# A change to a kernel

A Trainium2 kernel in Tile. Each change is traced through the code before it is run; then its result is given, and at the end why.

## The inputs

From the reference program:

~~~python
D_MODEL = 2048
BATCH = 1
SEQ = 512
DEPTH = 1
CHUNK = 64
Q_BLOCK = 128
HEAD_DIM = 64
N_HEADS_DIFF = D_MODEL // (4 * HEAD_DIM)
N_HEADS_SB = D_MODEL // (4 * HEAD_DIM)
N_HEADS_CH = D_MODEL // (4 * HEAD_DIM)
DIFF_WIDTH = N_HEADS_DIFF * 2 * HEAD_DIM
SB_WIDTH = N_HEADS_SB * HEAD_DIM
CH_WIDTH = N_HEADS_CH * HEAD_DIM
MIX_WIDTH = DIFF_WIDTH + SB_WIDTH + CH_WIDTH
QKV_WIDTH = 3 * MIX_WIDTH
LEFT_CHUNKS = 8
BAND = (LEFT_CHUNKS + 1) * CHUNK
MAX_REL = 128
N_REL = (CHUNK - 1) + MAX_REL + 1
D_FF = 5632
CONV_WIDTH = 3
NORM_EPS = 1e-6
SUBLN_EPS = 1e-5
kernel_name = 'hybrid_chunk_causal_diff_sb_band_encoder'
_drawn_inputs = setup_inputs
def setup_inputs(seed: int = 0) -> dict:
    key = jax.random.key(seed)
    ks = jax.random.split(key, 20)
    def nrm(k, shape, scale):
        return jax.random.normal(k, shape, jnp.float32) * scale
    def gain(k, shape):
        return 1.0 + nrm(k, shape, 0.05)
    return {
        'x': nrm(ks[0], (BATCH, SEQ, D_MODEL), 1.0),
        'attn_norm': gain(ks[1], (DEPTH, D_MODEL)),
        'w_qkv': nrm(ks[2], (DEPTH, D_MODEL, QKV_WIDTH), D_MODEL ** -0.5),
        'lambda_q1': nrm(ks[3], (DEPTH, HEAD_DIM), 0.1),
        'lambda_k1': nrm(ks[4], (DEPTH, HEAD_DIM), 0.1),
        'lambda_q2': nrm(ks[5], (DEPTH, HEAD_DIM), 0.1),
        'lambda_k2': nrm(ks[6], (DEPTH, HEAD_DIM), 0.1),
        'diff_subln': gain(ks[7], (DEPTH, 2 * HEAD_DIM)),
        'sb_norm': gain(ks[8], (DEPTH, N_HEADS_SB, HEAD_DIM)),
        'rel_bias': nrm(ks[9], (DEPTH, N_HEADS_CH, N_REL), 0.2),
        'ch_norm': gain(ks[10], (DEPTH, N_HEADS_CH, HEAD_DIM)),
        'w_o': nrm(ks[11], (DEPTH, MIX_WIDTH, D_MODEL), MIX_WIDTH ** -0.5),
        'ffn_norm': gain(ks[12], (DEPTH, D_MODEL)),
        'w_gate': nrm(ks[13], (DEPTH, D_MODEL, D_FF), D_MODEL ** -0.5),
        'w_up': nrm(ks[14], (DEPTH, D_MODEL, D_FF), D_MODEL ** -0.5),
        'conv_w': nrm(ks[15], (DEPTH, CONV_WIDTH, D_FF), CONV_WIDTH ** -0.5),
        'conv_b': nrm(ks[16], (DEPTH, D_FF), 0.02),
        'w_down': nrm(ks[17], (DEPTH, D_FF, D_MODEL), D_FF ** -0.5),
        'final_norm': gain(ks[18], (D_MODEL,)),
    }
def setup_inputs(seed=0):
    import zlib
    import numpy as np
    out = dict(_drawn_inputs(seed))
    spreads = {}
    factors = {'lambda_q1': 4.379,
     'lambda_k1': 3.175,
     'lambda_q2': 64.0,
     'sb_norm': 2.939,
     'ch_norm': 2.73,
     'conv_b': 6.856,
     'diff_subln': 4.242,
     'ffn_norm': 3.115}
    for name, (base, spread) in spreads.items():
        noise = np.random.default_rng([zlib.crc32(name.encode()), seed]).standard_normal(out[name].shape)
        drawn = base * np.exp(spread * noise) if base else spread * noise
        out[name] = jnp.asarray(drawn.astype(out[name].dtype))
    for name, factor in factors.items():
        out[name] = (out[name] * factor).astype(out[name].dtype)
    return out
~~~

## The kernel

This version passes the check below. Parts that the changes do not touch are left out, as marked.

~~~python
from contextlib import ExitStack
import concourse.bass as bass
import concourse.tile as tile
from concourse import mybir
from concourse.masks import make_identity
from concourse._compat import with_exitstack
F32 = mybir.dt.float32
F32R = mybir.dt.float32r
AF = mybir.ActivationFunctionType
ALU = mybir.AluOpType
PSUM = bass.MemoryType.PSUM
DRAM = bass.MemoryType.DRAM
P = 128
S = 512
D = 2048
KT = D // P
NB = S // P
HD = 64
NFT = 44
CH = 4
NCH = NFT // CH
NSEV = 40
NEG = -3.0e38
FAR = -(2.0**127)
SB_WAIT = 28
WARM = 22
NORM_EPS = 1e-6
SUBLN_EPS = 1e-5
LAM_INIT = 0.2
WID = [512, 384, 256, 128]
OFF = [128, 640, 1024, 0]
TRI = 1280
PAD = 128
C_AN, C_FN, C_LN, C_CB, C_CW, C_SUB, C_SB, C_CH, C_END = 0, 16, 32, 48, 92, 224, 225, 229, 233
@with_exitstack
def trunk(ctx, tc, xT, wqkv, wo, wo15, wgu, wd, par, lam4, rel, out):
    nc = tc.nc
    sync, act, dve, pool, pe = nc.sync, nc.scalar, nc.vector, nc.gpsimd, nc.tensor
    ctx.enter_context(tc.manual_schedule(engines={mybir.EngineType.PE}))
    const = ctx.enter_context(tc.tile_pool(name="const", bufs=1))
    wraw = ctx.enter_context(tc.tile_pool(name="wraw", bufs=2))
    wspl = ctx.enter_context(tc.tile_pool(name="wspl", bufs=3))
    big = ctx.enter_context(tc.tile_pool(name="big", bufs=1))
    dram = ctx.enter_context(tc.tile_pool(name="dram", bufs=1, space=DRAM))
    ps_acc = ctx.enter_context(tc.tile_pool(name="ps_acc", bufs=4, space=PSUM))
    ps_att = ctx.enter_context(tc.tile_pool(name="ps_att", bufs=4, space=PSUM))
    def split(hi, lo, src):
        a = act.copy(out=hi, in_=src)
        d = dve.tensor_tensor(out=lo, in0=src, in1=hi.bitcast(F32), op=ALU.subtract)
        return a.ins, d.ins
    def mm3(o, l, r, start, stop, on=False):
        for i, (x, y) in enumerate(((0, 1), (1, 0), (0, 0))):
            pe.matmul(o, l[x], r[y], start=start and i == 0, stop=stop and i == 2, skip_group_check=on)
    def load_unit(src, to=None):
        raw = wraw.tile([P, 2048], F32, tag="raw", name="raw")
        sync.dma_start(raw, src)
        halves = []
        for h in range(2):
            if to is None:
                wh = wspl.tile([P, 1024], F32R, tag="wh", name="wh")
                wl = wspl.tile([P, 1024], F32R, tag="wl", name="wl")
# ... lines 62 to 66 left out
    def acc_bank(name="acc"):
        return ps_acc.tile([P, S], F32, tag="acc", name=name)
    def att_bank(name="att"):
        return ps_att.tile([P, S], F32, tag="att", name=name)
    def rsqrt(dst, ssq, n, eps, tmp, key, bufs=6, tag="t2", direct=False):
        w = ssq.shape[-1]
        v, y = [tmp.tile([P, S], F32, tag=tag, name=f"{name}_{key}", bufs=bufs)[:, 0:w] for name in "vy"]
# ... lines 74 to 78 left out
        act.activation(y, y, AF.Exp, scale=-0.5)
        q = tmp.tile([P, S], F32, tag=tag, name=f"q_{key}", bufs=bufs)[:, 0:w]
        act.activation(q, y, AF.Square)
        dve.scalar_tensor_tensor(out=q, in0=q, scalar=-0.5, in1=v, op0=ALU.mult, op1=ALU.mult)
        dst = q if dst is None else dst
        dve.scalar_tensor_tensor(out=dst, in0=q, scalar=1.5, in1=y, op0=ALU.add, op1=ALU.mult)
        return dst
    epsilon = const.tile([P, 1], F32, name="epsilon")
    pool.memset(epsilon, NORM_EPS)
    pt = const.tile([P, C_END], F32, name="pt")
    act.dma_start(pt, par)
    act.preload_act_table_set("natural_log_exp_and_others")
    y_dram = dram.tile([P, KT, S], F32, name="y_dram")
    x_dram = dram.tile([P, KT, S], F32, name="x_dram")
    ab_dram = dram.tile([P, 2, NSEV, S // 2], F32, name="ab_dram")
    t_dram = dram.tile([P, 4, NSEV // 2, S // 2], F32, name="t_dram")
    a_dram = dram.tile([P, NFT - NSEV, S], F32, name="a_dram")
# ... lines 96 to 100 left out
    s_dram = {key: dram.tile([P, 2048], F32, name="s_dram%d_%d_%d" % key) for key in s_parts}
    c_dram = dram.tile([P, NB, D], F32, name="c_dram")
    b_dram = dram.tile([P, KT // 2, 4, S // 2], F32, name="b_dram")
    def feature_tiles(tag, name, dtype=F32R):
        pairs = [big.tile([P, 2, S], dtype, tag=f"{tag}{j}", name=f"{name}{j}") for j in range(KT // 2)]
        return [t[:, i, :] for t in pairs for i in range(2)]
    hh, hl = feature_tiles("bh", "hh"), feature_tiles("bl", "hl")
    rs1 = const.tile([P, S], F32, tag="rs", name="rs1")
    rs1c = const.tile([P, NB], F32, name="rs1c")
    nlam = const.tile([P, 1], F32, name="nlam")
    subg = const.tile([P, 1], F32, name="subg")
    ident = const.tile([P, P], F32, name="ident")
    ones_r = const.tile([P, P], F32R, name="ones_r")
    ones = ones_r.bitcast(F32)
    pair1 = const.tile([P, P], F32R, name="pair1")
    def part(h, k):
        return h[0][k], h[1][k]
    h1 = (hh, hl)
    def project_T(halves, h, dst, ks=range(KT), first=0, last=KT - 1):
        for k in ks:
            wh, wl = halves[k // 8]
            c = (k % 8) * P
            mm3(dst, (wh[:, c : c + P], wl[:, c : c + P]), part(h, k), k == first, k == last)
    parted = []
    def start_up(tmp, places, load_next):
        units = [[], []]
        xs = []
        def load_w(u, h, piece=0, pieces=1):
            if h == piece == 0:
                raw[0] = wraw.tile([P, 2048], F32, tag="raw", name="raw")
            if piece == 0:
                wh = wspl.tile([P, 1024], F32R, tag="wh", name="wh")
                wl = wspl.tile([P, 1024], F32R, tag="wl", name="wl")
                units[u].append((wh, wl))
            wh, wl = units[u][h]
            n = 1024 // pieces
            src, dst = slice(h * 1024 + piece * n, h * 1024 + (piece + 1) * n), slice(piece * n, (piece + 1) * n)
            sync.dma_start(raw[0][:, src], wqkv[u, :, src])
            split(wh[:, dst], wl[:, dst], raw[0][:, src])
        def split_x(j, i):
            k = 2 * j + i
            gain = pt[:, C_AN + k : C_AN + k + 1]
            act.activation(hh[k], xs[j][:, i, :], AF.Copy, scale=gain)
            parted[:] = [
                dve.scalar_tensor_tensor(
                    out=hl[k], in0=xs[j][:, i, :], scalar=gain, in1=hh[k].bitcast(F32), op0=ALU.mult, op1=ALU.subtract
                ).ins
            ]
        raw = [None]
        ssum = tmp.tile([P, S], F32, tag="t2", name="ssum")
        for j in range(KT // 2):
            pool_, tag = places[j]
            xs.append(pool_.tile([P, 2, S], F32, tag=tag, name="xin"))
            if j == 0:
                for i in range(2):
                    sync.dma_start(xs[j][:, i, :], xT[:, i, :])
                    split_x(j, i)
                    load_w(0, 0, i, 4)
                for i in (2, 3):
                    load_w(0, 0, i, 4)
            else:
                sync.dma_start(xs[j], xT[:, 2 * j : 2 * j + 2, :])
                for i in range(2):
                    split_x(j, i)
                if j % 2 == 0:
                    load_w(j // 4, j // 2 % 2)
        load_next()
        for j in range(KT // 2):
            act.activation(xs[j], xs[j], AF.Square)
            if j > 0:
                dve.tensor_tensor(out=xs[0], in0=xs[0], in1=xs[j], op=ALU.add)
        dve.tensor_tensor(out=ssum, in0=xs[0][:, 0, :], in1=xs[0][:, 1, :], op=ALU.add)
        return units, ssum
    def input_scale(tmp, ssum):
        ssq = att_bank("ssq1")
        pe.matmul(ssq, ones, ssum, start=True, stop=True)
        rsqrt(rs1, ssq, D, NORM_EPS, tmp, "n1")
    def input_scale_columns():
        tr = att_bank("tr1")
        for i in range(NB):
            pe.transpose(out=tr[:, i * P : (i + 1) * P], in_=rs1[:, i * P : (i + 1) * P], identity=ident)
        dve.tensor_copy(rs1c, tr.rearrange("p (i t) -> p i t", t=P)[:, :, 0])
    def constants(tmp, khigh):
        make_identity(nc, ident)
        pool.memset(pair1.bitcast(F32), 0.0)
        pool.memset(pair1[0:HD, 0:HD].bitcast(F32), 1.0)
        pool.memset(pair1[HD:P, HD:P].bitcast(F32), 1.0)
        pool.memset(khigh[0][HD:P].bitcast(F32), 0.0)
        pool.memset(khigh[1][0:HD].bitcast(F32), 0.0)
        dist = tmp.tile([P, S], F32, tag="bias", name="dist", bufs=2)
        pool.iota(dist.bitcast(mybir.dt.int32), pattern=[[-1, S]], base=384, channel_multiplier=1)
        with tc.issue_after(parted[0]):
            dve.tensor_copy(dist, dist.bitcast(mybir.dt.int32))
        dve.scalar_tensor_tensor(out=dist, in0=dist, scalar=-1.0, in1=dist, op0=ALU.mult, op1=ALU.min)
        dve.memset(dist[0:HD, S - HD : S], NEG)
        scr = tmp.tile([P, S], F32, tag="t2", name="scr")
        lam_in = scr[:, 0 : 4 * HD].rearrange("p (a b) -> p a b", b=HD)
        lam_t = scr[:, 4 * HD : 6 * HD].rearrange("p (a b) -> p a b", b=HD)
        lam_s = scr[:, 6 * HD : 6 * HD + 2]
        sync.dma_start(scr[:, 0 : 4 * HD], lam4.partition_broadcast(P))
        dve.tensor_tensor(out=lam_t, in0=lam_in[:, 0::2, :], in1=lam_in[:, 1::2, :], op=ALU.mult)
        dve.tensor_reduce(out=lam_s, in_=lam_t, op=ALU.add, axis=mybir.AxisListType.X)
        act.activation(lam_s, lam_s, AF.Exp)
        dve.tensor_tensor(out=nlam, in0=lam_s[:, 1:2], in1=lam_s[:, 0:1], op=ALU.subtract)
        dve.tensor_scalar(out=nlam, in0=nlam, scalar1=-LAM_INIT, scalar2=None, op0=ALU.add)
        dve.tensor_scalar(out=subg, in0=pt[:, C_SUB : C_SUB + 1], scalar1=1.0 - LAM_INIT, scalar2=None, op0=ALU.mult)
        return dist
    y1 = [None, None]
    with ExitStack() as actx:
        qk = actx.enter_context(tc.tile_pool(name="qk", bufs=2))
        vp = actx.enter_context(tc.tile_pool(name="vp", bufs=4))
        tmp = actx.enter_context(tc.tile_pool(name="tmp", bufs=6))
        f5 = actx.enter_context(tc.tile_pool(name="f5", bufs=4))
        r10 = actx.enter_context(tc.tile_pool(name="r10", bufs=2))
        sm = actx.enter_context(tc.tile_pool(name="sm", bufs=3))
        LO, HI = slice(0, HD), slice(HD, P)
        khp = actx.enter_context(tc.tile_pool(name="khp", bufs=1))
        khigh = [khp.tile([P, S], F32R, tag=f"kh{c}", name=f"kh{c}") for c in range(2)]
        def values_unit(m, s, banks, halves):
            for kk in range(8):
                k = 8 * s + kk
                wh, wl = halves[kk // 4]
                c = (kk % 4) * 256
                for i in range(NB):
                    t = slice(i * P, (i + 1) * P)
                    mm3(
                        banks[i // 2][:, (i % 2) * 256 : (i % 2) * 256 + 256],
                        (hh[k][:, t], hl[k][:, t]),
                        (wh[:, c : c + 256], wl[:, c : c + 256]),
                        k == 0 and i % 2 == 0,
                        k == KT - 1 and i % 2 == 1,
                    )
                    if i % 2:
                        yield
        def values_out(m, banks):
            vs = []
            for g in range(2):
                if m < 4:
                    v = vp.tile([P, 2, NB, P], F32R, tag="v", name="v")
                    vs.append((v[:, 0], v[:, 1]))
                else:
                    v = vp.tile([P, NB, 5 * HD], F32R, tag="v", name="vv")
                    pool.memset(v[:, :, 2 * HD : 3 * HD].bitcast(F32), 0.0)
                    vs.append(v)
            for i in range(NB):
                r = rs1c[:, i : i + 1]
                for g in range(2):
                    o = (i % 2) * 256 + g * P
                    b = banks[i // 2][:, o : o + P]
                    if m < 4:
                        parts = [(vs[g][0][:, i, :], vs[g][1][:, i, :], b)]
                    else:
                        v = vs[g][:, i, :]
                        parts = [
                            (v[:, 3 * HD : 4 * HD], v[:, 4 * HD : 5 * HD], b[:, LO]),
                            (v[:, HD : 2 * HD], v[:, 0:HD], b[:, HI]),
                        ]
                    for vh, vl, b in parts:
                        act.activation(vh, b, AF.Copy, scale=r)
                        dve.scalar_tensor_tensor(
                            out=vl, in0=b, scalar=r, in1=vh.bitcast(F32), op0=ALU.mult, op1=ALU.subtract
                        )
            return vs
        def project_head(n, nxt):
            u = HEADS_AT + 2 * n
            q_bank, k_bank = acc_bank("q"), acc_bank("k")
            for j, bank in enumerate((q_bank, k_bank)):
                halves = nxt()
                for k in range(KT):
                    project_T(halves, h1, bank, (k,))
                    yield
                f = tmp.tile([P, S], F32, tag="t2", name="f")
                scale = HD**-0.5 if j == 0 else 1.0
                dve.scalar_tensor_tensor(out=f, in0=bank, scalar=scale, in1=rs1, op0=ALU.mult, op1=ALU.mult)
                a0 = qk.tile([P, S], F32R, tag=f"a0{j}", name=f"a0{j}")
                a1 = qk.tile([P, S], F32R, tag=f"a1{j}", name=f"a1{j}")
                if j == 0:
                    act.copy(out=a0[LO], in_=f[LO])
                    act.copy(out=a1[HI], in_=f[HI])
                    h0, h1_ = a0[LO], a1[HI]
                    l0, l1 = a0[HI], a1[LO]
                    qs = (a0, a1)
                else:
                    kh = khigh
                    act.copy(out=kh[0][LO], in_=f[LO])
                    act.copy(out=kh[1][HI], in_=f[HI])
                    h0, h1_ = kh[0][LO], kh[1][HI]
                    l0, l1 = a0[LO], a1[HI]
                    act.copy(out=a0[HI], in_=h0.bitcast(F32))
                    act.copy(out=a1[LO], in_=h1_.bitcast(F32))
                    ks = (a0, a1)
                dve.tensor_tensor(out=l0, in0=f[LO], in1=h0.bitcast(F32), op=ALU.subtract)
                dve.tensor_tensor(out=l1, in0=f[HI], in1=h1_.bitcast(F32), op=ALU.subtract)
            ready[n] = (qs, ks, kh)
        def parts():
            ts = [r10.tile([P, PAD + TRI], F32R, tag=t, name=t) for t in ("rh", "rl")]
            for t in ts:
                pool.memset(t[:, 0:PAD].bitcast(F32), 0.0)
            return [t[:, PAD:] for t in ts], [t for t in ts]
        def by_key(p, j):
            return (p[:, 0 : 2 * P], 2) if j == NB - 1 else (p[:, PAD + OFF[j] : PAD + OFF[j] + WID[j]], j)
        def block_scores(qkh, c, i, bank, strict=False):
            q, k, kh = qkh
            qt, kt = slice(i * P, (i + 1) * P), slice(0, max(i + 1, 2) * P)
            pe.matmul(bank[:, kt], q[c][:, qt], k[c][:, kt], start=True, stop=False)
            pe.matmul(bank[:, kt], q[c][:, qt], kh[c][:, kt], start=False, stop=not strict)
            if strict:
                w = P if i == 0 else 2 * P
                kt = slice((i + 1) * P - w, (i + 1) * P)
                pe.matmul(bank[:, kt], far[0], far[1][:, 2 * P - w :], start=False, stop=True)
        UOFF = [0, 128, 384, 768]
        def softmax_block(qkh, c, i, bias, dst, sums, n):
# ... lines 313 to 315 left out
            mx = sm.tile([P, 1], F32, tag="mx", name="mx")
# ... lines 317 to 328 left out
        def transposed(w):
            (ph, pl), p = parts()
            for j in reversed(range(NB)):
                bank = att_bank("tr")
                for i in range(j, NB):
                    o = UOFF[i] + j * P
                    pe.transpose(out=bank[:, (i - j) * P : (i - j + 1) * P], in_=w[:, o : o + P], identity=ident)
                t = slice(OFF[j], OFF[j] + WID[j])
                split(ph[:, t], pl[:, t], bank[:, 0 : WID[j]])
                yield 1
            return p
        def values_pair(c, v, p, c_tile, o):
            bank = att_bank("pv")
            first, second = (slice(3 * HD, 5 * HD), slice(2 * HD, 4 * HD)) if c == 0 else (slice(0, P), slice(HD, 3 * HD))
            for j in range(NB):
                (ph, i), (pl, _) = by_key(p[0], j), by_key(p[1], j)
                pe.matmul(bank[:, i * P : S], v[:, j, second], pl, start=j == 0, stop=False)
                pe.matmul(bank[:, i * P : S], v[:, j, first], ph, start=False, stop=j == NB - 1)
            rows, other = ((LO, HI), (HI, LO))[c]
            act.copy(out=c_tile[rows], in_=bank[other])
            dve.tensor_tensor(out=o[rows], in0=bank[rows], in1=c_tile[rows], op=ALU.add)
        def finish(o, summer, n, eps, gain, slot):
            sq = tmp.tile([P, S], F32, tag="t2", name="osq")
            squared = act.activation(sq, o, AF.Square).ins
            sh = tmp.tile([P, S], F32R, tag="t2", name="osh")
            sl = tmp.tile([P, S], F32R, tag="t2", name="osl")
# ... lines 355 to 360 left out
            def last():
                split(y1[0][slot], y1[1][slot], o)
# ... lines 363 to 375 left out
        def o_tile():
            return tmp.tile([P, S], F32, tag="t2", name="o")
        def diff_head(h, qkh, vs):
            bias = bias_diff
            dve.tensor_scalar(out=bias, in0=bias, scalar1=0.5, scalar2=None, op0=ALU.mult)
            w = f5.tile([P, TRI], F32, tag="f5", name="w")
            for i in reversed(range(NB)):
                n = (i + 1) * P
                pr = f5.tile([P, 2, S], F32, tag="f5", name="pr")
                sums = sm.tile([P, 2], F32, tag="sums", name="sums")
                for c in range(2):
                    softmax_block(qkh, c, i, bias, pr[:, c, 0:n], sums, c)
                r = sm.tile([P, 2], F32, tag="r", name="r")
# ... lines 389 to 413 left out
        def pair_out(vs, p0, p1, gain, slot):
            v = vs()
            o, ct = o_tile(), tmp.tile([P, S], F32, tag="t2", name="ct")
            values_pair(0, v, p0, ct, o)
            yield 2
            values_pair(1, v, p1, ct, o)
            yield 1
            yield from finish(o, pair1, HD, NORM_EPS, gain, slot)
        biases, rels = [], [rel[i] for i in range(8)]
        def load_bias():
            if rels:
                biases.append(tmp.tile([P, S], F32, tag="bias", name="rbias", bufs=2))
                b, r = biases[-1], rels.pop(0)
                dve.memset(b[0:HD, S - HD : S], NEG)
                act.dma_start(b[HD:P], r[HD:P])
                act.dma_start(b[0:HD, 0 : S - HD], r[0:HD, 0 : S - HD])
        def chunk_pair(p, qkh, vs):
            ws = []
            for c in range(2):
                bias = biases.pop(0)
                w = f5.tile([P, TRI], F32, tag="f5", name="w")
                ws.append(w)
                for i in reversed(range(NB)):
                    n = (i + 1) * P
                    sums = sm.tile([P, 2], F32, tag="sums", name="sums")
                    t = w[:, UOFF[i] : UOFF[i] + n]
                    softmax_block(qkh, c, i, bias, t, sums, 0)
                    r = sm.tile([P, 2], F32, tag="r", name="r")
# ... lines 442 to 451 left out
        def stick_pair(p, qkh, vs):
            zs = []
            for c in range(2):
                z = f5.tile([P, TRI], F32, tag="f5", name="z")
# ... lines 456 to 462 left out
                l = f5.tile([P, TRI], F32, tag="f5", name="l")
# ... lines 464 to 478 left out
        TOTAL = {diff_head: 30, stick_pair: 33 + SB_WAIT, chunk_pair: 39}
        NH, HEADS_AT = 16, 16
        ready, vtiles, pending, far = {}, {}, [], []
        def far_masks():
            t = tmp.tile([P, S], F32R, tag="bias", name="far", bufs=2)
            b = tmp.tile([P, S], F32, tag="t2", name="diagonal")
# ... lines 485 to 498 left out
        def unit_order():
            yield from (HEADS_AT, HEADS_AT + 1)
            for n in range(NH):
                if n + 1 < NH:
                    yield from (HEADS_AT + 2 * n + 2, HEADS_AT + 2 * n + 3)
                if n + 2 < NH:
                    yield n + 2
        def load_last():
            raw = wraw.tile([P, 4, P], F32, tag="raw", name="wlast")
            sync.dma_start(raw, wo15)
            wh = wspl.tile([P, 4, P], F32R, tag="wh", name="whl")
            wl = wspl.tile([P, 4, P], F32R, tag="wl", name="wll")
            split(wh, wl, raw)
            return wh, wl
# ... lines 513 to 515 left out
        def load_next():
            if order:
                src = order.pop(0)
                ahead.append(load_last() if src is None else load_unit(src))
        def nxt():
            load_next()
            return ahead.pop(0)
        def head(n):
            f, i = ((diff_head, n), (stick_pair, n - 8), (chunk_pair, n - 12))[(n >= 8) + (n >= 12)]
            return f(i, ready.pop(n), lambda: vtiles[n // 2][n % 2]), TOTAL[f]
        def following(n):
            yield from project_head(n + 1, nxt)
            m, s = (n + 2) // 2, n % 2
            if s == 0:
                vbanks[:] = [acc_bank("v0"), acc_bank("v1")]
            yield from values_unit(m, s, vbanks, nxt())
            if s == 1:
                vtiles[m] = values_out(m, vbanks)
        def weave(n, others, count, lead=0, slack=0, last=True):
            att, total = head(n)
            done, emitted = 0, lead
            for _ in range(lead):
                next(others)
            for w in att:
                done += w
                while emitted < count and (emitted - lead) * (total + slack) < done * (count - lead):
                    emitted += 1
                    next(others, None)
            for _ in others if last else ():
                pass
        def load_y(k, n):
            yi = wraw.tile([P, 4, S], F32, tag="raw", name="yi")
            sync.dma_start(yi[:, 0:n, :], y_dram[:, k : k + n, :])
            for i in range(n):
                split(y1[0][k + i], y1[1][k + i], yi[:, i, :])
        def first_outputs():
# ... lines 552 to 557 left out
            for _ in last:
                pass
            for u in range(4):
                halves = nxt()
                if u < 2:
                    wo_banks.extend([acc_bank("wo"), acc_bank("wo")])
                for k4 in range(8 * (u // 2), 8 * (u // 2) + 8, 4):
                    if u == 0:
                        load_y(k4 + 4, 4)
                    if u == 1 and k4 == 4:
                        load_y(12, 2)
                        pending.pop(0)()
                    for h in range(2):
                        for k in range(k4, min(k4 + 4, KT - 1)):
                            project_T([halves[h]] * 2, y1, wo_banks[u % 2 * 2 + h], (k,))
                            yield
        wo_banks = []
        vbanks = [acc_bank("v0"), acc_bank("v1")]
        pool.memset(ones, 1.0)
        idle = att_bank("idle")
        for _ in range(WARM):
            pe.matmul(idle[:, 0:P], ones_r, ones_r, start=True, stop=True)
        E = mybir.EngineType
        with tc.manual_schedule(engines={E.PE, E.DVE, E.Activation}):
            v_first, ssum1 = start_up(tmp, [(f5, "f5")] * 4 + [(r10, "rh"), (r10, "rl")] * 2, load_next)
        for s in range(2):
            for _ in values_unit(0, s, vbanks, v_first[s]):
                pass
        first = project_head(0, nxt)
        for _ in range(KT):
            next(first)
        bias_diff = constants(tmp, khigh)
        input_scale(tmp, ssum1)
        for _ in first:
            pass
        input_scale_columns()
        vtiles[0] = values_out(0, vbanks)
        for n in range(NH - 2):
            if n == 7:
# ... lines 597 to 600 left out
        last = first_outputs()
        weave(NH - 2, last, 46, last=False)
        weave(NH - 1, last, 46, 2, 14)
        pending.pop(0)()
        whl, wll = nxt()
        for m in range(4):
            mm3(wo_banks[m], (whl[:, m, :], wll[:, m, :]), part(y1, KT - 1), False, True)
    rs2 = const.tile([P, S], F32, tag="rs", name="rs2")
    h2p = ctx.enter_context(tc.tile_pool(name="h2p", bufs=1))
    ssum2 = h2p.tile([P, S], F32, tag="ssum", name="ssum2")
    h2 = []
    for n in "hl":
        pairs = [h2p.tile([P, 2, S], F32R, tag=f"h2{n}{j}", name=f"h2{n}{j}") for j in range(KT // 2)]
        h2.append([t[:, i, :] for t in pairs for i in range(2)])
    with ExitStack() as actx:
        st = actx.enter_context(tc.tile_pool(name="st2", bufs=3))
        def residual(m, bank):
            xr = st.tile([P, S], F32, tag="xr", name="xr")
# ... lines 619 to 621 left out
            xg = st.tile([P, S], F32, tag="t2", name="xg2")
# ... lines 623 to 626 left out
            sq = st.tile([P, S], F32, tag="t2", name="sq2")
# ... lines 628 to 639 left out
    with ExitStack() as actx:
        r4 = actx.enter_context(tc.tile_pool(name="r4", bufs=5))
        fp = actx.enter_context(tc.tile_pool(name="fp", bufs=2))
        gp = actx.enter_context(tc.tile_pool(name="gp", bufs=2))
        HS = S // 2
        def convolved(f, g):
            cv = fp.tile([P, S], F32, tag="cv", name="cv", bufs=1)
# ... lines 647 to 664 left out
        def new_g():
            g = gp.tile([P, 2 + 2 * S], F32, tag="g", name="g")
            pool.memset(g[:, 0:2], 0.0)
            return g, g[:, 2 + S : 2 + 2 * S]
        def store(f, u):
            if f < NSEV:
                pool.dma_start(ab_dram[:, :, f, :], u.rearrange("p (a b) -> p a b", b=HS))
            else:
                pool.dma_start(a_dram[:, f - NSEV, :], u)
        def tile_before(f):
            ts = [second[f % 2 * 2 + t][0].bitcast(F32)[:, 3, :] for t in range(2)]
            for t in range(2):
                sync.dma_start(ts[t], ab_dram[:, t, f - 4, :])
            return ts
        def token_sums(f, b11, b12, u, t12, t34):
            b21, b22 = u[:, 0:HS], u[:, HS:S]
            t1, t2, t3, t4 = t12[:, 0:HS], t12[:, HS:S], t34[:, 0:HS], t34[:, HS:S]
            dve.tensor_tensor(out=t1, in0=b11, in1=b12, op=ALU.subtract)
            dve.tensor_tensor(out=t3, in0=b22, in1=b12, op=ALU.subtract)
            for dst, x, y in ((t2, b22, t1), (t4, t2, b21)):
                dve.scalar_tensor_tensor(out=dst, in0=x, scalar=-1.0, in1=y, op0=ALU.mult, op1=ALU.subtract)
            for n, t in ((0, t12), (2, t34)):
                pool.dma_start(t_dram[:, n : n + 2, f // 8 * 4 + f % 4, :], t.rearrange("p (a b) -> p a b", b=HS))
# ... lines 688 to 702 left out
        def parts_of(pool_, tag, j, src, n):
            p = [pool_.tile([P, 4, HS], F32R, tag=f"{tag}{x}{j}", name=f"{tag}{x}{j}") for x in "hl"]
            split(p[0][:, 0:n, :], p[1][:, 0:n, :], src[:, 0:n, :])
            return p
        def sums(j):
            xt = r4.tile([P, 2, S], F32, tag="r", name="xt")
            b = r4.tile([P, 4, HS], F32, tag="r", name="b")
            t = r4.tile([P, 4, HS], F32, tag="r", name="t")
# ... lines 711 to 727 left out
        def blocks(j):
            b = r4.tile([P, 3, HS], F32, tag="r", name="b")
            sync.dma_start(b, b_dram[:, j, 1:4, :])
            return parts_of(h2p, "h2", j, b, 3)
        def strassen(f, first=False, last=False):
            half = slice(0, 1024), slice(1024, 2048)
            g, u = new_g()
            def block(name):
                return r4.tile([P, 1024], F32, tag="r", name=name)
            a21 = block("a21") if first else None
            a11 = block("a11")
            z = wraw.tile([P, 2, 1024], F32, tag="raw", name="z")
# ... lines 740 to 747 left out
            def later():
                a12, a22 = block("a12"), block("a22")
                sync.dma_start(a12, wgu[f, 0][:, half[1]])
                behind.append(sync.dma_start(a22, wgu[f, 1][:, half[1]]).ins)
                return a12, a22
            def halves(src):
                wh = wspl.tile([P, 1024], F32R, tag="wh", name="wh")
                wl = wspl.tile([P, 1024], F32R, tag="wl", name="wl")
                last_split[:] = split(wh, wl, src)
                return wh, wl
            def add(dst, x):
                dve.tensor_tensor(out=dst, in0=dst, in1=x, op=ALU.add)
            bank1, bank2 = acc_bank("c1"), acc_bank("c2")
            lo, hi = slice(0, HS), slice(HS, S)
            before, behind = None, []
            U = fp.tile([P, HS], F32, tag="U", name="U", bufs=2)
            X = fp.tile([P, HS], F32, tag="X", name="X", bufs=1)
            def product(w, comb, n, dst, start, stop):
                for k in range(8):
                    c = slice(k * P, (k + 1) * P)
                    h = comb[k]
                    mm3(dst, (w[0][:, c], w[1][:, c]), (h[0][:, n, :], h[1][:, n, :]), start and k == 0, stop and k == 7, True)
            def p1(start):
                product(w1, second, 0, bank1[:, lo], start, not start)
            def p6(start):
                product(w6, sums_, 1, bank1[:, hi], start, not start)
            def p57():
                product(halves(z[:, 0, :]), sums_, 0, bank2[:, lo], True, False)
                product(halves(z[:, 1, :]), sums_, 2, bank2[:, hi], False, True)
            def snap1():
                act.copy(out=U, in_=bank1[:, lo])
                dve.tensor_tensor(out=U, in0=bank1[:, hi], in1=U, op=ALU.add)
            def snap2():
                dve.tensor_tensor(out=X, in0=bank2[:, lo], in1=U, op=ALU.add)
                dve.tensor_tensor(out=u[:, hi], in0=bank2[:, hi], in1=X, op=ALU.add)
            def p2():
                product(w2, second, 1, bank1[:, lo], False, True)
                act.copy(out=g[:, 2 : 2 + HS], in_=bank1[:, lo])
            def p3(bank, alone):
                product(halves(a12), second, 2, bank[:, lo], alone, alone)
            def p4():
                product(halves(a22), sums_, 3, bank2[:, hi], False, True)
            def raw_product(w, rows, tok, dst, start):
                for k in range(8):
                    c = slice(k * P, (k + 1) * P)
                    h = part(h2, rows + k)
                    mm3(dst, (w[0][:, c], w[1][:, c]), (h[0][:, tok], h[1][:, tok]), start and k == 0, k == 7, True)
# ... lines 795 to 867 left out
        NPLAIN = 4
# ... lines 869 to 876 left out
    with ExitStack() as actx:
        rw = actx.enter_context(tc.tile_pool(name="rw", bufs=2))
        fe = actx.enter_context(tc.tile_pool(name="fe", bufs=2))
        ep = actx.enter_context(tc.tile_pool(name="ep", bufs=1))
        HS = S // 2
        with tc.issue_after(silu):
            act.preload_act_table_set("natural_log_exp_and_others")
        def pair(n, dtype=F32R, name="w"):
            pool_, tag, j = (big, "b", n) if n < 8 else (h2p, "h2", n - 8)
            return [pool_.tile([P, 1024], dtype, tag=f"{tag}{x}{j}", name=f"{name}{x}") for x in "hl"]
        def order_of(nb):
            first = (1, 6, 5, 7) if nb == 1 else (1, 5, 7, 6)
            return [(n, b) for b in range(nb) for n in first] + [(n, b) for n in (2, 3, 4) for b in range(nb)]
        PIECES = [(c, min(4, NSEV // CH - c) // 2) for c in range(0, NSEV // CH, 4)]
        early = [t for b in range(2) for t in pair(8 + b, F32, "f")]
        def features(piece, i):
            c, nb = PIECES[piece]
            n, b = order_of(nb)[i]
            src = early.pop(0) if early else fe.tile([P, 1024], F32, tag="f", name="f")
            if n <= 3:
                k = (c + 2 * b + int(n > 1)) * CH
                pool.dma_start(src, ab_dram[:, int(n == 3), k : k + CH, :].rearrange("p a b -> p (a b)"))
            else:
                k = (c // 2 + b) * CH
                t = {5: 0, 6: 1, 7: 2, 4: 3}[n]
                pool.dma_start(src, t_dram[:, t, k : k + CH, :].rearrange("p a b -> p (a b)"))
            return src
        def feature_parts(i, src):
            p = pair(10 + i if i < 6 else i - 6, name="f")
            split(*p, src)
            return p
        raws = [0]
        def next_raw(src):
            raws[0] += 1
            raw = (rw, wraw)[raws[0] % 2].tile([P, 2048], F32, tag="raw", name="raw")
            sync.dma_start(raw, src)
            return raw
        def weights(src):
            raw = next_raw(src)
            return [raw.rearrange("p (m i c) -> p m i c", m=4, i=4)[:, :, 2 * h : 2 * h + 2, :] for h in range(2)]
        def add(dst, x, y):
            dve.tensor_tensor(out=dst, in0=x, in1=y, op=ALU.add)
        class Seven:
            def __init__(self, c, nb, g, fs):
                self.c, self.g, self.fs, self.nb = c, g, fs, nb
                self.banks, self.s2 = {}, {}
                self.order = order_of(nb)
                self.nstep = 2 * len(self.order)
                self.read = dict(zip((12, 17, 18, 23, 27, 30), range(6)))
            def load(self):
                c, g = self.c, self.g
                w = {}
                for b in range(self.nb):
                    w["11", b] = weights(wd[c + 2 * b, g])
                    w["22", b], w["21", b] = [weights(s_dram[c + 2 * b, g, n]) for n in (1, 3)]
                for j, name in enumerate(("12", "x22")):
                    for b in range(self.nb):
                        w[name, b] = weights(wd[c + 2 * b + 1, g + j])
                self.w = w
# ... lines 936 to 948 left out
            def prepare_6(self, k):
                n, b = self.order[k // 2]
                h, w = k % 2, self.w
                if self.nb == 1:
                    n, h = 7 if k in (1, 2) else 0, k - 1
                if n == 7:
                    if h == 0:
                        self.s2[b] = [t.rearrange("p (m i c) -> p m i c", m=4, i=2) for t in pair(8 + b, F32, "s")]
                    add(self.s2[b][h], w["22", b][h], w["11", b][h])
            def parts(self, between):
                src = self.src
                wh = wspl.tile([P, 1024], F32R, tag="wh", name="wh")
                wl = wspl.tile([P, 1024], F32R, tag="wl", name="wl")
                hv, lv = [w.rearrange("p (i m c) -> p m i c", i=2, m=4) for w in (wh, wl)]
                act.copy(out=hv, in_=src)
                between()
                dve.tensor_tensor(out=lv, in0=src, in1=hv.bitcast(F32), op=ALU.subtract)
                self.ws = wh, wl
# ... lines 967 to 986 left out
            def put(self, e, row, t):
                col = slice((self.g + row) * S, (self.g + row + 1) * S)
                pool.dma_start(c_dram[:, 2 * t : 2 * t + 2, col], e, accum_op=ALU.add if self.c else ALU.bypass)
            def out_tile(self):
                return ep.tile([P, 2, S], F32, tag="e", name="c")
            def load_sums(self, row):
                g = self.g + row
                for t, e in reversed(list(enumerate(pair((1, 2, 3, 9)[g], F32, "c")))):
                    c_last[g, t] = e.rearrange("p (t c) -> p t c", t=2)
                    pool.dma_start(c_last[g, t], c_dram[:, 2 * t : 2 * t + 2, g * S : (g + 1) * S])
            def last_sums(self, k):
                r = self.banks
                def onto(row, t, n=None):
                    e = c_last[self.g + row, t]
                    if n is None:
                        add(e, self.U, e)
                    else:
                        for i in range(2):
                            add(e[:, i, :], r[n][i], e[:, i, :])
                if k == 2:
                    self.U = fe.tile([P, 2, S], F32, tag="f", name="U")
# ... lines 1008 to 1024 left out
            def sums(self, k):
# ... lines 1026 to 1028 left out
                if k == 0:
                    self.U = ep.tile([P, 2, S], F32, tag="u", name="U")
# ... lines 1031 to 1057 left out
        FIRST = dict(enumerate((0, 1, 2, 4, 6, 8, 9, 12, 14, 16, 19, 20, 22), 1))
        NEXT = dict(enumerate((8, 9, 13, 20, 22, 24, 26, 36, 37, 40, 44, 48, 50, 52)))
# ... lines 1060 to 1067 left out
        def load_features():
            if wanted:
                n, i = wanted.pop(0)
                loaded.append(features(n, i))
        def split_features(n, i):
            fs[n][order_of(PIECES[n][1])[i]] = feature_parts(i, loaded.pop(0))
        kept, a_last, raws_last, x2 = {}, [], {}, {}
        def split_weights(g, h):
            if h == 0:
                if g < 3:
                    kept[g] = [pair(n, name="k") for n in ((6, 7), (14, 15), (0, 8))[g]]
                else:
                    kept[g] = [[wspl.tile([P, 1024], F32R, tag=f"w{x}", name=f"w{x}") for x in "hl"] for _ in range(2)]
            split(*[w.rearrange("p (i m c) -> p m i c", i=2, m=4) for w in kept[g][h]], raws_last[g][h])
        def split_gated(h):
            a_last.append([t.rearrange("p (a b) -> p a b", b=S) for t in pair(4 + h, name="a")])
            split(*a_last[h], raws_last["a"][h])
        def load_residual(n):
            for i, t in enumerate(pair(10 + n, F32, "x")):
                g = 2 * n + i
                x2[g] = t.rearrange("p (a b) -> p a b", b=HS)
                pool.dma_start(x2[g], x_dram[:, 4 * g : 4 * g + 4, 0:HS])
        for _ in range(4):
# ... lines 1091 to 1093 left out
        E = mybir.EngineType
        with tc.manual_schedule(engines={E.PE, E.DVE, E.Activation, E.SP, E.Pool}):
# ... lines 1096 to 1100 left out
            for s in range(len(steps)):
# ... lines 1102 to 1125 left out
                if (u, k) == (last - 1, 5):
                    raws_last["a"] = [ep.tile([P, 2, S], F32, tag=tag, name="araw") for tag in "ue"]
# ... lines 1128 to 1133 left out
            PARTS = [(0, 1), (2,), (3,)]
            rs3 = const.tile([P, S], F32, tag="rs", name="rs3")
            sqs = [t for n in (12, 13) for t in pair(n, F32, "q")]
            ep_sq = h2p.tile([P, S], F32, tag="ssum", name="q3")
            xs3 = {}
            for p in (1, 2):
                xs3[p] = rw.tile([P, KT, P], F32, tag="raw", name="x3")
                pool.dma_start(xs3[p], x_dram[:, :, (p + 1) * P : (p + 2) * P])
            def load_last(g):
                raw = wraw.tile([P, 2048], F32, tag="raw", name="raw")
                sync.dma_start(raw, wd[NCH - 1, g])
                v = raw.rearrange("p (m i c) -> p m i c", m=4, i=4)
                raws_last[g] = [v[:, :, 2 * h : 2 * h + 2, :] for h in range(2)]
            def width(p):
                return len(PARTS[p]) * P
            def x_of(p, g):
                return x2[g] if p == 0 else xs3[p][:, 4 * g : 4 * g + 4, :]
            def products(p, g, halfway=None):
                for t in PARTS[p]:
                    q = slice(t * P, (t + 1) * P)
# ... lines 1154 to 1167 left out
            def sums_on(g, t, bank):
                c = c_last[g, t // 2][:, t % 2, :]
                dve.tensor_tensor(out=c, in0=bank, in1=c, op=ALU.subtract if g % 2 else ALU.add)
            def square_of(p, g):
                w = 4 * width(p)
                if g == 0:
                    return sqs[p % 2][:, 0:w]
                if p == 2:
                    return (sqs[2], sqs[3], ep_sq)[g - 1][:, 0:w]
                return sqs[2 + g % 2][:, 0:w]
            def gains(p, g):
                for m in range(4):
                    x = x_of(p, g)[:, m, :]
                    act.activation(x, x, AF.Copy, scale=pt[:, C_LN + 4 * g + m : C_LN + 4 * g + m + 1])
# ... lines 1182 to 1203 left out
            class Temporaries:
                places = [(ep, "u"), (ep, "e"), (fe, "f")]
                def tile(self, shape, dtype, tag, name, bufs):
                    pool_, tag = self.places[0]
                    self.places.append(self.places.pop(0))
                    return pool_.tile([P, 1024], dtype, tag=tag, name=name)[:, 0:S]
            def fold(p):
                w, s = width(p), square_of(p, 0)
                add(s[:, 0 : 2 * w], s[:, 0 : 2 * w], s[:, 2 * w : 4 * w])
                add(s[:, 0:w], s[:, 0:w], s[:, w : 2 * w])
            def scale_of(p):
# ... lines 1215 to 1227 left out
                v, y, q = [roots.tile([P, S], F32, None, f"{x}_n3{p}", 0)[:, 0:w] for x in "vyq"]
# ... lines 1229 to 1237 left out
            def leave(p, g, queue):
                w = width(p)
                t = slice(PARTS[p][0] * P, PARTS[p][0] * P + w)
                x = x_of(p, g)
                dve.tensor_tensor(out=x, in0=x, in1=rs3[:, t].unsqueeze(1).to_broadcast([P, 4, w]), op=ALU.mult)
                queue.dma_start(out[:, 4 * g : 4 * g + 4, t], x)
            items = [(p, g) for p in range(3) for g in range(4)]
            scales = [scale_of(p) for p in range(3)]
            def middle():
                turn(2, 2)
                next(scales[1])
# ... lines 1249 to 1284 left out
    def unit(w):
        return w.reshape(KT, P, P).transpose(1, 0, 2).reshape(P, 2048)
# ... lines 1287 to 1296 left out
    wqkv = np.stack(units)
# ... lines 1298 to 1322 left out
    xT = np.asarray(i["x"])[0].T.reshape(KT, P, S).transpose(1, 0, 2)
    return {"xT": xT, "wqkv": wqkv, "wo": wo, "wo15": wo15, "wgu": wgu, "wd": wd, "par": par, "lam4": lam4, "rel": rel}
def kernel(**inputs):
# ... lines 1326 to 1332 left out
    for name, a in _layout(inputs).items():
        a = np.ascontiguousarray(a)
        arrays[f"in_{name}"] = a
        args.append(nc.dram_tensor(f"in_{name}", a.shape, _mybir.dt.from_np(a.dtype), kind="ExternalInput").ap())
    args.append(nc.dram_tensor("out_0", (P, KT, S), F32, kind="ExternalOutput").ap())
# ... lines 1338 to 1342 left out
~~~

## The check

Each version is built for the chip and then run in the instruction-level simulator with its race detector on. The run must end, and the outputs must be finite and agree with the reference within bounds. A version can fail by a data race, a semaphore race, a deadlock, NaN or inf, wrong values, a read of memory that it has not written, or a refusal by the build. The simulator fills memory that was never written with NaN and refuses most reads of bytes that still belong to an earlier tile. Tile gives a tile its slot at its first write; tiles of one tag take their slots in the order in which the code first writes them, while other ready work may be reordered; a deadlock over slots is found when the kernel is built.

## Change 1, to the kernel above

~~~diff
--- before.py
+++ after.py
@@ -23,7 +23,7 @@
 NEG = -3.0e38
 FAR = -(2.0**127)
 SB_WAIT = 28
-WARM = 22
+WARM = 12
 NORM_EPS = 1e-6
 SUBLN_EPS = 1e-5
 LAM_INIT = 0.2
@@ -125,25 +125,25 @@
     def start_up(tmp, places, load_next):
         units = [[], []]
         xs = []
-        def load_w(u, h, piece=0, pieces=1):
-            if h == piece == 0:
+        def load_w(u, first, n):
+            if first == 0:
                 raw[0] = wraw.tile([P, 2048], F32, tag="raw", name="raw")
-            if piece == 0:
+            h, c = first // 1024, first % 1024
+            if c == 0:
                 wh = wspl.tile([P, 1024], F32R, tag="wh", name="wh")
                 wl = wspl.tile([P, 1024], F32R, tag="wl", name="wl")
                 units[u].append((wh, wl))
             wh, wl = units[u][h]
-            n = 1024 // pieces
-            src, dst = slice(h * 1024 + piece * n, h * 1024 + (piece + 1) * n), slice(piece * n, (piece + 1) * n)
-            sync.dma_start(raw[0][:, src], wqkv[u, :, src])
-            split(wh[:, dst], wl[:, dst], raw[0][:, src])
-        def split_x(j, i):
-            k = 2 * j + i
+            r = raw[0][:, first : first + n]
+            sync.dma_start(r, wqkv[u, :, first : first + n])
+            return lambda: split(wh[:, c : c + n], wl[:, c : c + n], r)
+        def split_x(k):
             gain = pt[:, C_AN + k : C_AN + k + 1]
-            act.activation(hh[k], xs[j][:, i, :], AF.Copy, scale=gain)
+            x = xs[k // 2][:, k % 2, :]
+            act.activation(hh[k], x, AF.Copy, scale=gain)
             parted[:] = [
                 dve.scalar_tensor_tensor(
-                    out=hl[k], in0=xs[j][:, i, :], scalar=gain, in1=hh[k].bitcast(F32), op0=ALU.mult, op1=ALU.subtract
+                    out=hl[k], in0=x, scalar=gain, in1=hh[k].bitcast(F32), op0=ALU.mult, op1=ALU.subtract
                 ).ins
             ]
         raw = [None]
@@ -151,19 +151,19 @@
         for j in range(KT // 2):
             pool_, tag = places[j]
             xs.append(pool_.tile([P, 2, S], F32, tag=tag, name="xin"))
-            if j == 0:
-                for i in range(2):
-                    sync.dma_start(xs[j][:, i, :], xT[:, i, :])
-                    split_x(j, i)
-                    load_w(0, 0, i, 4)
-                for i in (2, 3):
-                    load_w(0, 0, i, 4)
+            u, c = j // 4, j % 4 * 512
+            if j < 2:
+                for k in (2 * j, 2 * j + 1):
+                    sync.dma_start(xs[j][:, k % 2, :], xT[:, k, :])
+                    split_w = load_w(u, c + k % 2 * 256, 256)
+                    split_x(k)
+                    split_w()
             else:
                 sync.dma_start(xs[j], xT[:, 2 * j : 2 * j + 2, :])
-                for i in range(2):
-                    split_x(j, i)
-                if j % 2 == 0:
-                    load_w(j // 4, j // 2 % 2)
+                split_w = load_w(u, c, 512)
+                split_x(2 * j)
+                split_w()
+                split_x(2 * j + 1)
         load_next()
         for j in range(KT // 2):
             act.activation(xs[j], xs[j], AF.Square)
@@ -216,6 +216,19 @@
         LO, HI = slice(0, HD), slice(HD, P)
         khp = actx.enter_context(tc.tile_pool(name="khp", bufs=1))
         khigh = [khp.tile([P, S], F32R, tag=f"kh{c}", name=f"kh{c}") for c in range(2)]
+        def values_start(banks, halves):
+            for k in range(8):
+                w = [p[:, (k % 4) * 256 : (k % 4) * 256 + 256] for p in halves[k // 4]]
+                for n, (x, y) in enumerate(((0, 0), (1, 0), (0, 1))):
+                    for i in range(NB):
+                        o = (i % 2) * 256
+                        pe.matmul(
+                            banks[i // 2][:, o : o + 256],
+                            (hh, hl)[x][k][:, i * P : (i + 1) * P],
+                            w[y],
+                            start=k == n == 0 and i % 2 == 0,
+                            stop=False,
+                        )
         def values_unit(m, s, banks, halves):
             for kk in range(8):
                 k = 8 * s + kk
@@ -575,16 +588,17 @@
         vbanks = [acc_bank("v0"), acc_bank("v1")]
         pool.memset(ones, 1.0)
         idle = att_bank("idle")
+        dve.memset(hl[KT - 1].bitcast(F32), 1.0)
         for _ in range(WARM):
-            pe.matmul(idle[:, 0:P], ones_r, ones_r, start=True, stop=True)
+            pe.matmul(idle, ones_r, hl[KT - 1], start=True, stop=True)
         E = mybir.EngineType
         with tc.manual_schedule(engines={E.PE, E.DVE, E.Activation}):
             v_first, ssum1 = start_up(tmp, [(f5, "f5")] * 4 + [(r10, "rh"), (r10, "rl")] * 2, load_next)
-        for s in range(2):
-            for _ in values_unit(0, s, vbanks, v_first[s]):
-                pass
+        values_start(vbanks, v_first[0])
+        for _ in values_unit(0, 1, vbanks, v_first[1]):
+            pass
         first = project_head(0, nxt)
-        for _ in range(KT):
+        for _ in range(KT + 4):
             next(first)
         bias_diff = constants(tmp, khigh)
         input_scale(tmp, ssum1)
~~~

### Trace

1. The hunks in order.
 - `WARM` goes from 22 to 12.
 - `load_w(u, first, n)` now loads columns `first..first+n` of a raw tile and returns a lambda that splits them; `split_x(k)` takes one index. Tags touched: raw, wh, wl.
 - The `start_up` loop interleaves x and weight pieces: 256 columns for j<2, 512 for j≥2.
 - `values_start` is new: 8 k-tiles into `vbanks`, with each term's four token blocks in a row.
 - The warm-up writes all of `idle` from `ones_r` and `hl[KT-1]`, after `dve.memset(hl[KT - 1].bitcast(F32), 1.0)`.
 - Unit 0 goes through `values_start`, unit 1 through `values_unit(0, 1, ...)`; `first` is advanced KT+4 times, not KT.

2. Piece coverage. u = j//4, c = j%4*512.
 - j=0: k=0 gives first=0, k=1 gives first=256, n=256.
 - j=1: c=512, k=2 gives 512, k=3 gives 768. So 0..1024 is covered.
 - j=2: first=1024, n=512, h=1, c=0, a new wh/wl pair. j=3: 1536, h=1, c=512.
 - j=4: u=1, first=0, a new raw and a new pair. j=5: 512. j=6: 1024, a new pair. j=7: 1536.
 Both units are fully loaded, four pairs in all. `units[u][h]` exists at each use, because the append happens at c==0, before the index. Coverage closes.

3. Could the lambda bind the wrong values? `wh, wl, c, n, r` are locals of one `load_w` call, so each lambda has its own, and each is called before the next `load_w`. `raw[0]` is read into `r` inside the call. Closed.

4. Slots of wh/wl: `wspl` has bufs=3 and four pairs are needed, then `load_next` asks for more. The fourth pair is first written at j=6 and takes the slot of the first pair (unit 0, h=0), read by `values_start` for k=0..3. PE is in manual order. Do those matmuls wait on anything behind j=6 in a manual engine?
 - They need hh/hl[0..3] and the first pair, all written in j=0 and j=1.
 - DVE and Activation are in manual order inside the block. The split at j=6 stalls ACT until PE passes k=3 of unit 0.
 - PE reaches that after the warm-up, which needs `ones` and the memset of hl[15].
 No cycle. In the old code the fourth pair was likewise first written at j=6, by `load_w(1, 1)`.

5. `load_next()` after the loop needs a raw slot and up to two more pairs. Raw: unit 0 and unit 1 take the two slots; the third waits for unit 0's splits, issued already. Its pairs (fifth and sixth) wait for pairs two and three: unit 0 h=1, read by `values_start` k=4..7, and unit 1 h=0, read by `values_unit(0,1)` kk=0..3. Those matmuls need hh/hl up to k=11, all split in the loop before `load_next`. The squares queue on ACT behind these splits, and no vbanks matmul needs them. Closed.

6. Order between x splits and weight splits on ACT/DVE. For j≥2: `split_x(2j)`, `split_w()`, `split_x(2j+1)`. Each waits only for its own DMA on SP. SP is not in the inner manual list. The x tiles use f5 (bufs 4) and rh, rl (bufs 2 each): eight xin tiles, eight slots, none reused before the squares. Closed.

7. The memset of hl[15]. `hl[k]` is F32R, `[:, i, :]` of a pair tile; `hl[15]` is the second half of the last pair, [128, 512].
 - The memset is the tile's first write, so it gives the slot; big has bufs=1 and each tag (`bl7`) holds this tile first.
 - The bitcast to F32 mirrors `pool.memset(pair1.bitcast(F32), 0.0)`, whose result also feeds matmuls as F32R.
 - The matmul is ones_r [128,128] stationary, moving [128,512], output [128,512] F32: 2048 bytes, one bank.
 Legal.

8. Does the later write of hl[15] race the warm-up reads? `split_x(15)` writes `hl[k]` with `scalar_tensor_tensor` on DVE; the twelve matmuls read the same tile. Tile tracks write-after-read through the tile and sets the semaphore. The memset is traced before the manual DVE block, so could DVE place it after the block? The later write carries a write-after-write and write-after-read dependence on it, and the warm-up matmuls precede every other PE instruction, so a legal order must issue the memset first. The DVE write of k=15 waits on PE's warm-up alone. `hl[14]`, in the other half, is unaffected in data. Closed.

9. `idle` in `ps_att`: four slots, one used, never read; released after the matmuls. Later att banks (`ssq1`, `tr1`) wait for it at most. Every warm-up matmul has start and stop. Closed.

10. `values_start` arithmetic. The old loop ran mm3 pairs (x,y) in (0,1),(1,0),(0,0), l = (hh,hl), r = (wh,wl). The new terms are (0,0),(1,0),(0,1) with x selecting hh/hl and y selecting w: hh·wh, hl·wh, hh·wl. The same three products; only the order of summing changes. `halves[k // 4]` and `(k % 4) * 256` agree with `values_unit` (`kk // 4`, `(kk % 4) * 256`). The first three-term order reads wh first and wl last, both written by one `split`.

11. The start flags, two groups per bank. Bank 0 holds i=0 (columns 0..255) and i=1 (256..511); bank 1 holds i=2, 3.
 - k=0, n=0: i=0 start=True clears the bank's bits, writes 0..255. i=1 start=False finds clear bits, overwrites 256..511. i=2 starts bank 1, i=3 overwrites.
 - n=1, n=2: `k == n == 0` means k==n and n==0, so False; all add.
 - k=4: all False, add. k=7: add.
 The Trainium skill's PSUM page says only the first matmul in a bank should carry the clear, with disjoint columns; that holds. Then unit 1: `k == 0` is False for k=8..15, and stop falls at k=15, i odd, on its last term.

12. Would the group check object, with `skip_group_check` absent? In the old code mm3 also ran with `on=False`, with i=1 of k=0 at start=False following i=0 of the same bank, and stop only on odd i. The new code opens and closes the same banks with the same flags, with i=1's first write again following i=0's start. The difference is that i=1's first write comes one matmul after i=0's start rather than three. Bits are set by i=0's single write on its own columns only. Nothing new for the check to see.

13. `first` advanced KT+4 = 20. `project_head` yields once per k: 16 for q, then at the 17th `next` it runs the q evacuation, `nxt()` for the second unit, and k's first four.
 - The evacuation reads `rs1` in `scalar_tensor_tensor(... in1=rs1 ...)`. Who writes rs1? `input_scale(tmp, ssum1)`, called after `constants`, which comes after the loop.
 - In the old code KT nexts stop at the yield after k=15 of q; the evacuation ran in `for _ in first`, after `input_scale`. In the new code the 17th `next` passes it, before any write to rs1.
 The read is thus traced before its producer. Tile orders by traced access, so this read sees an unwritten tile, and the later write by `rsqrt` becomes a write-after-read.

14. Does anything write rs1 earlier? Its lines: `rs1 = const.tile(...)`; `rsqrt(rs1, ...)` in `input_scale`; reads in `input_scale_columns` and `project_head`. The elided lines of `far_masks` come later. Nothing in `start_up` names rs1. So the q evacuation of head 0 multiplies by bytes never written. A tile with no slot yet is met by a read first, which the build may reject or the simulator fills with NaN and reports as an unwritten read.

15. The remaining places: the second bank `k_bank` at trips 17 to 20 takes the halves from `nxt()`; acc has four banks, v0, v1, q, k. `constants` writes khigh zeros before the k evacuation, which still runs after it. That order holds, since 20 nexts stop inside the k projection.

16. Forecast: the one fault is certain on every schedule: `rs1` is read by the evacuation in the 17th `next(first)` before `input_scale` writes it. Its form is a read of memory that nothing has written. The NaN it would yield comes later than the read itself, and a refusal by the builder is the lesser alternative. The start-up reshuffle, the warm-up and `values_start` hold.

Verdict before the run: it reads memory that it has not written, or goes out of bounds (chance of passing: 3 in 100).

### Result

The version read memory that it had not written, or went out of bounds.

~~~text
RuntimeError: Attempt to read data for sbuf tensor rs1_125 (id: 24) accessed memory that's uninitialized
~~~

## Trying a fix

Steps 13 and 14 found this fault: `rs1_125` (id: 24) in the message is `rs1`, read at the 17th of the KT + 4 = 20 calls. A repair must stop at `KT`, because `project_head` evacuates q right after that yield.

~~~diff
--- before.py
+++ after.py
@@ -599,5 +599,5 @@
             pass
         first = project_head(0, nxt)
-        for _ in range(KT + 4):
+        for _ in range(KT):
             next(first)
         bias_diff = constants(tmp, khigh)
~~~

After 16 calls the generator rests at q's last yield, so `input_scale` writes `rs1` before `for _ in first` reads it, as in the kernel that passed. The pieces, `values_start` and the wider warm-up stay. Nothing new is allocated. The risk left is a second fault that the early stop hid, in the rewritten start-up order or in the memset of `hl[KT - 1]`; steps 4 to 12 speak against one. Chance of passing: 91 in 100.

The patched version passed the check.

The run confirms that `rs1` is written before the evacuation reads it; the patched version was not run on a chip. This cures the fault, and gives up the four k steps traced ahead of `input_scale`. "A repair must stop at `KT`" is false: emitting q's evacuation after `input_scale` would keep them. The printed code shows no second place to mend. No run tested the other hunks alone.

## Why change 1 failed

Tile draws no dependency that makes a read wait for a write that comes after it in code order. The rule is the check's statement that memory which has not been written must as a rule not be read.

The same evacuation line stands in the original kernel. There the loop stopped one resumption short of it, and `input_scale` ran before `for _ in first`.

On a chip (not run) head 0's q would be scaled by whatever those SBUF bytes held, so it would be harmed.

The trace in hindsight. The forecast was right. Step 13 decided it by counting yields, and step 14 found no printed earlier writer of `rs1`, with some lines left out.

Step 8 is false in "waits on PE's warm-up alone": the write of `hl[15]` also reads `x`, loaded by DMA, and `hh[k]`, written by Activation. Its conclusion stands.

Step 6 is false in "Each waits only for its own DMA on SP": by step 4 the split at j=6 also waits for PE to release the first pair's slots, by step 8 the DVE write of `hl[15]` waits for the warm-up, and every DVE subtraction reads what Activation wrote. Its slot count for the x tiles stands.

Step 13's "at the 17th `next` ... k's first four" is false if read literally: the 17th reaches only k=0, and the 20th reaches k=3, as step 15 says.

Step 14 left open whether the build would reject the read; the message shows the simulator refused it. Step 12 reasoned about the group check without a run; the patched version keeps `values_start` and the new warm-up and passes, so the check accepts both.

To carry over. When a change advances a generator by more steps, count its yields and list what runs between the old and new stopping points. Check that every tile read there, here `rs1`, has its writer earlier in code order.
